# A change to a kernel

A Trainium2 kernel in Tile. Each change is traced through the code before it is run; then its result is given, and at the end why.

## The inputs

From the reference program:

~~~python
D_MODEL = 1024
BATCH = 1
SEQ = 1024
DEPTH = 2
HEAD_DIM = 64
N_HEADS = D_MODEL // HEAD_DIM
HEADS_A = 3 * N_HEADS // 8
HEADS_B = N_HEADS // 4
KV_HEADS_B = HEADS_B // 2
HEADS_C = N_HEADS - HEADS_A - HEADS_B
DILATED_PAIRS = ((128, 1), (512, 4), (2048, 16))
WINDOW_B = 128
MLSTM_CHUNK = 64
CONV_WIDTH = 5
FORGET_BIAS_LO = 3.0
FORGET_BIAS_HI = 6.0
N_BUCKETS = 32
REL_MAX_DIST = 1024
D_FF = -(-8 * D_MODEL // (3 * 256)) * 256
PLE_DIM = 256
EPS = 1e-6
NEG = -1e30
COL_SIZES = (HEADS_A * HEAD_DIM,) * 3 + (HEADS_B * HEAD_DIM, KV_HEADS_B * HEAD_DIM, KV_HEADS_B * HEAD_DIM) + (HEADS_C * HEAD_DIM,) * 4 + (4 * HEADS_C,)
D_IN = sum(COL_SIZES)
kernel_name = "hybrid_dilated_swa_mlstm_encoder"
_drawn_inputs = setup_inputs
def setup_inputs(seed: int = 0) -> dict:
    key = jax.random.key(seed)
    ks = jax.random.split(key, 16)
    f32 = jnp.float32
    def nrm(k, shape, s):
        return jax.random.normal(k, shape, f32) * s
    fb = jnp.linspace(FORGET_BIAS_LO, FORGET_BIAS_HI, HEADS_C, dtype=f32)
    zb = jnp.zeros((HEADS_C,), f32)
    return {
        'x': nrm(ks[0], (BATCH, SEQ, D_MODEL), 1.0),
        'p': nrm(ks[1], (DEPTH, BATCH, SEQ, PLE_DIM), 1.0),
        'rel_bias': nrm(ks[2], (N_BUCKETS, HEADS_A + HEADS_B), 0.2),
        'attn_norm': 1.0 + nrm(ks[3], (DEPTH, D_MODEL), 0.05),
        'w_in': nrm(ks[4], (DEPTH, D_MODEL, D_IN), D_MODEL ** -0.5),
        'qk_conv': nrm(ks[5], (DEPTH, CONV_WIDTH, 2 * HEADS_C * HEAD_DIM), CONV_WIDTH ** -0.5),
        'gate_bias': jnp.concatenate([zb, fb, zb, fb])[None] + nrm(ks[6], (DEPTH, 4 * HEADS_C), 0.1),
        'sink_logits': nrm(ks[7], (DEPTH, HEADS_B), 0.5),
        'mlstm_norm': 1.0 + nrm(ks[8], (DEPTH, HEADS_C * HEAD_DIM), 0.05),
        'w_out': nrm(ks[9], (DEPTH, D_MODEL, D_MODEL), D_MODEL ** -0.5),
        'ffn_norm': 1.0 + nrm(ks[10], (DEPTH, D_MODEL), 0.05),
        'w_up': nrm(ks[11], (DEPTH, D_MODEL, 2 * D_FF), D_MODEL ** -0.5),
        'w_down': nrm(ks[12], (DEPTH, D_FF, D_MODEL), D_FF ** -0.5),
        'ple_proj': nrm(ks[13], (DEPTH, PLE_DIM, D_MODEL), PLE_DIM ** -0.5),
        'ple_gate': nrm(ks[14], (DEPTH, D_MODEL, D_MODEL), D_MODEL ** -0.5),
        'final_norm': 1.0 + nrm(ks[15], (D_MODEL,), 0.05),
    }
def setup_inputs(seed=0):
    import zlib
    import numpy as np
    out = dict(_drawn_inputs(seed))
    spreads = {}
    factors = {'sink_logits': 64.0, 'rel_bias': 2.682}
    for name, (base, spread) in spreads.items():
        noise = np.random.default_rng([zlib.crc32(name.encode()), seed]).standard_normal(out[name].shape)
        drawn = base * np.exp(spread * noise) if base else spread * noise
        out[name] = __import__('jax').numpy.asarray(drawn.astype(out[name].dtype))
    for name, factor in factors.items():
        out[name] = (out[name] * factor).astype(out[name].dtype)
    return out
~~~

## The kernel

This version passes the check below. Parts that the changes do not touch are left out, as marked.

~~~python
import math
from contextlib import ExitStack
import numpy as np
import concourse.bass as bass
import concourse.tile as tile
from concourse import bacc as _bacc
from concourse import mybir
from concourse._compat import with_exitstack
from concourse.bass_utils import run_bass_kernel_spmd
from concourse.masks import make_identity
F32 = mybir.dt.float32
F32R = mybir.dt.float32r
AF = mybir.ActivationFunctionType
OP = mybir.AluOpType
AX = mybir.AxisListType
PSUM = bass.MemoryType.PSUM
DRAM = bass.MemoryType.DRAM
P = 128
S = 1024
D = 1024
DEPTH = 2
HD = 64
HA, HB, HC = 6, 4, 6
DFF = 2816
NFF = DFF // P
PLE = 256
NB = 32
EPS = 1e-6
NEG = -1e30
KT = D // P
NCH = S // P
GROUPS = ((64, 1, 1), (64, 4, 1), (128, 8, 2), (128, 1, 1))
FFN_CHUNKS = (8, 6, 6, 2)
NHEAD = 2
NLATE = 2
NIN = 26
def ap_of(base, dims, offset):
    return bass.AP(base.tensor, base.offset + offset, dims)
def mix(*streams):
    live = [[0.0, i, g, rate] for i, (g, rate) in enumerate(streams)]
    now = 0.0
    while live:
        for s in sorted(live, key=lambda e: e[:2]):
            try:
                cost = next(s[2])
            except StopIteration:
                live.remove(s)
                break
            if cost is not None:
                now = max(now, s[0])
                s[0] += cost * s[3]
                break
            s[0] = max(s[0], now)
        else:
            raise RuntimeError("every stream waits for another")
def drain(g):
    for _ in g:
        pass
class Trunk:
    def __init__(self, ctx, tc, t):
        self.tc, self.nc, self.t = tc, tc.nc, t
        self.pinned = False
        ent = ctx.enter_context
        self.const = ent(tc.tile_pool(name="const", bufs=1))
        self.big = ent(tc.tile_pool(name="big", bufs=16))
        self.rhs = ent(tc.tile_pool(name="rhs", bufs=32))
        self.sm = ent(tc.tile_pool(name="sm", bufs=2))
        self.ps = ent(tc.tile_pool(name="ps", bufs=1, space=PSUM))
        self.dram = ent(tc.tile_pool(name="dram", bufs=1, space=DRAM))
        self.att = None
        self.n = 0
        self.jobs = []
        self.njob = 0
        self.idma = 0
        self.isplit = 0
        self.wslot = self.slot
        self.beside = False
        self.weng = None
        self.spare = []
        self.ahead = 2
        self.raw = {}
        self.hl = {}
    def nm(self, s):
        self.n += 1
        return f"{s}{self.n}"
    def slot(self, s, dt=F32):
        return self.big.tile([P, S], dt, tag="s4", name=self.nm(s))
    def aslot(self, s, dt=F32):
        return self.att.tile([P, S], dt, tag="a4", name=self.nm(s), bufs=7)
    def half(self, s, dt=F32):
        return self.sm.tile([P, 512], dt, tag="s2", name=self.nm(s), bufs=10)
    def bank(self, s, tag="a"):
        return self.ps.tile([P, 512], F32, tag=tag, name=self.nm(s), bufs=6 if tag == "a" else 2)
    def pairs(self, n, s, pool=None):
        pool = pool or self.rhs
        return [[tuple(pool.tile([P, 512], F32R, tag="hl", name=self.nm(s)) for _ in range(2)) for _ in range(2)]
                for _ in range(n)]
    def split(self, pair, src, cs=slice(0, 512), eng=None):
        nc = self.nc
        hi, lo = pair
        self.pin(nc.scalar.copy(hi[:, cs], src))
        self.pin((eng or nc.vector).tensor_tensor(lo[:, cs], src, hi.bitcast(F32)[:, cs], OP.subtract))
    def pin(self, ins):
        if self.pinned:
            self.tc.keep_in_program_order(ins)
    def plan(self, shape, *srcs):
        self.jobs.append((shape, srcs))
    def load(self, j):
        nc = self.nc
        while self.idma < len(self.jobs):
            shape, srcs = self.jobs[self.idma]
            if self.idma > j + (self.ahead if len(srcs) == 1 else 1):
                break
            n = math.prod(shape)
            ws = []
            for src in srcs:
                w = self.slot("wr")
                dst = w[:, :n]
                if len(shape) == 2:
                    dst = dst.rearrange("p (f c) -> p f c", f=shape[0])
                nc.sync.dma_start(dst, src)
                ws.append(w)
            self.raw[self.idma] = ws, n
            self.idma += 1
    def fetch(self, j, further=1):
        self.load(j)
        while self.isplit < len(self.jobs) and self.isplit <= j + further:
            if len(self.jobs[self.isplit][1]) > 1:
                break
            (w,), n = self.raw.pop(self.isplit)
            hl = self.wslot("wh", F32R), self.wslot("wl", F32R)
            self.split(hl, w[:, :n], slice(0, n), self.weng)
            self.hl[self.isplit] = hl
            self.isplit += 1
    def factors(self, j, skip=0):
        nc = self.nc
        self.load(j)
        (a, b), _ = self.raw.pop(j)
        self.isplit = j + 1
        ops = self.hl[j] = []
        lo, hi = slice(0, 512), slice(512, 1024)
        def put(src):
            w = self.slot("wf", F32R)
            ops.append((w[:, lo], w[:, hi]))
            self.split(ops[-1], src)
        for cs in (lo, hi)[skip:]:
            put(a[:, cs])
            yield
        s1, s2 = (self.fs.tile([P, 512], F32, tag="s", name=self.nm("s")) for _ in range(2))
        nc.gpsimd.tensor_tensor(s1, b[:, lo], b[:, hi], OP.add)
        nc.gpsimd.tensor_tensor(s2, s1, a[:, lo], OP.subtract)
        put(s2)
        yield
        put(s1)
        yield
        nc.gpsimd.tensor_tensor(s2, a[:, hi], s2, OP.subtract)
        put(s2)
        yield
        nc.gpsimd.tensor_tensor(s1, a[:, lo], b[:, lo], OP.subtract)
        put(s1)
        yield
        put(b[:, hi])
    def take(self, further=1):
        j = self.njob
        self.njob += 1
        self.fetch(j, further)
        return self.hl.pop(j)
    def product(self, hl, rhs, hf, ps, c0=0):
        nc = self.nc
        hi, lo = hl
        n = len(rhs)
        for k, r in enumerate(rhs):
            rh, rl = r[hf]
            ks = slice(c0 + k * P, c0 + k * P + P)
            nc.tensor.matmul(ps, hi[:, ks], rh, start=k == 0, stop=False)
            nc.tensor.matmul(ps, hi[:, ks], rl, start=False, stop=False)
            nc.tensor.matmul(ps, lo[:, ks], rh, start=False, stop=k == n - 1)
            if k < n - 1:
                yield 650.0
    def dense(self, rhs, halves, *evacs, after=None, tag="d"):
        hls = [self.take(int(e is evacs[-1] and len(evacs) == 1)) for e in evacs]
        for hf in halves:
            for i, evac in enumerate(evacs):
                ps = self.bank("pd", tag)
                yield from self.product(hls[i], rhs, hf, ps)
                if after is not None:
                    after()
                    after = None
                evac(hf, slice(hf * 512, hf * 512 + 512), ps)
                yield 650.0
    def setup(self):
        nc, t, c = self.nc, self.t, self.const
        self.ident = c.tile([P, P], F32, name="ident")
        make_identity(nc, self.ident)
        one = self.half("one")[:, 0:P]
        nc.vector.memset(one, 1.0)
        self.ones = c.tile([P, P], F32R, name="ones")
        nc.vector.tensor_copy(self.ones, one)
        self.eps = c.tile([P, 1], F32, name="eps")
        nc.vector.memset(self.eps, EPS)
    def settings(self):
        nc, t, c = self.nc, self.t, self.const
        self.convw = c.tile([P, DEPTH, 6, 5], F32, name="convw")
        nc.sync.dma_start(self.convw, t["convw"])
        self.mnorm = c.tile([P, DEPTH, 3], F32, name="mnorm")
        nc.sync.dma_start(self.mnorm, t["mnorm"])
        nc.vector.tensor_scalar(self.mnorm, self.mnorm, 0.5, None, OP.mult)
        self.gbias = c.tile([64, DEPTH, 2], F32, name="gbias")
        nc.sync.dma_start(self.gbias, t["gbias"])
        self.sink = c.tile([P, DEPTH * HB], F32, name="sink")
        nc.sync.dma_start(self.sink, ap_of(t["sink"], [[0, P], [1, DEPTH * HB]], 0))
        self.nsink = c.tile([P, DEPTH * HB], F32, name="nsink")
        nc.vector.tensor_scalar(self.nsink, self.sink, -1.0, None, OP.mult)
    def tables(self):
        nc, t = self.nc, self.t
        n = 4 * (HA + HB)
        self.vecd = self.dram.tile([4, HA + HB, 512], F32, name="vecd")
        self.vrep = self.dram.tile([4, HA + HB, P, 512], F32, name="vrep")
        rb, oh, mk, rbr, ohr = (self.rhs.tile([P, 512], dt, tag="hl", name=self.nm("tb")) for dt in (F32, F32, F32, F32R, F32R))
        nc.sync.dma_start(oh, t["onehot"])
        nc.gpsimd.memset(rb[:, :n], 0.0)
        for g in range(4):
            nc.sync.dma_start(rb[g * NB : g * NB + NB, g * (HA + HB) : (g + 1) * (HA + HB)], t["rel_bias"])
        nc.sync.dma_start(mk[:n], t["bandmask"])
        nc.gpsimd.tensor_copy(ohr, oh)
        nc.vector.tensor_copy(rbr[:, :n], rb[:, :n])
        nc.vector.tensor_tensor(rbr[:, n : 2 * n], rb[:, :n], rbr[:, :n].bitcast(F32), OP.subtract)
        ps = self.bank("pv")
        for i in range(2):
            nc.tensor.matmul(ps[:n], rbr[:, i * n : i * n + n], ohr, start=i == 0, stop=i == 1)
        nc.vector.tensor_tensor(mk[:n], ps[:n], mk[:n], OP.add)
        nc.sync.dma_start(self.vecd.rearrange("g h c -> (g h) c"), mk[:n])
    def copies(self):
        nc = self.nc
        for g in range(4):
            h0, nh = (HA, HB) if g == 3 else (0, HA)
            nc.sync.dma_start(self.vrep[g, h0 : h0 + nh], ap_of(self.vecd, [[512, nh], [0, P], [1, 512]], (g * (HA + HB) + h0) * 512))
    def scratch(self):
        self.xd = self.dram.tile([KT, P, S], F32, name="xd")
        self.ud = self.dram.tile([3, S, HA * 66], F32, name="ud")
        self.yd = self.dram.tile([S, (HA + HC) * HD], F32, name="yd")
        self.sgd = self.dram.tile([3, P, S], F32, name="sgd")
        self.gd = self.dram.tile([NFF, P, S], F32, name="gd")
        self.md = self.dram.tile([64, S], F32, name="md")
        self.ad = self.dram.tile([64, NCH], F32, name="ad")
    def toeplitz(self, dst, g, h0, nh, width, shift, rows):
        src = ap_of(self.vrep, [[511, rows], [P * 512, nh], [1, width]], (g * (HA + HB) + h0) * P * 512 + shift)
        self.nc.sync.dma_start(dst, src)
    def squares(self, acc, xs, k):
        nc = self.nc
        a = acc[k % 2]
        if k < 2:
            nc.scalar.activation(a, xs, AF.Square)
        else:
            sq = self.half("sq")
            nc.scalar.activation(sq, xs, AF.Square)
            (nc.gpsimd if k in (2, 4) else nc.vector).tensor_tensor(a, a, sq, OP.add)
    def rsqrt(self, r, v, t, scale):
        nc = self.nc
        nc.scalar.activation(r, v, AF.Ln, scale=scale, bias=self.eps)
        nc.vector.tensor_scalar(t, v, -0.5 * scale, -0.5 * EPS, OP.mult, OP.add)
        nc.scalar.activation(r, r, AF.Exp, scale=-0.5)
        nc.vector.tensor_tensor(t, t, r, OP.mult)
        nc.vector.tensor_tensor(t, t, r, OP.mult)
        nc.vector.scalar_tensor_tensor(r, t, 1.5, r, OP.add, OP.mult)
    def logs(self):
        self.tc.keep_in_program_order(self.nc.scalar.preload_act_table_set("natural_log_exp_and_others"))
    def rstd(self, acc):
        nc = self.nc
        ps = self.bank("pn")
        for i, a in enumerate(acc):
            hl = self.half("ah", F32R), self.half("al", F32R)
            self.split(hl, a)
            nc.tensor.matmul(ps, self.ones, hl[0], start=i == 0, stop=False)
            nc.tensor.matmul(ps, self.ones, hl[1], start=False, stop=i == 1)
        r, t = self.half("rs"), self.half("rt")
        self.rsqrt(r, ps, t, 1.0 / D)
        return r
    def normalise(self, x, gi, acc, h, hf):
        return lambda: self.normed(x, gi, self.rstd(acc), h, hf)
    def normed(self, x, gi, r, h, hf):
        nc = self.nc
        cs = slice(hf * 512, hf * 512 + 512)
        for k in range(KT):
            y = self.half("ny")
            h[k][hf] = tuple(self.rhs.tile([P, 512], F32R, tag="hl", name=self.nm("h")) for _ in range(2))
            hi, lo = h[k][hf]
            nc.vector.scalar_tensor_tensor(y, x[k][:, cs], self.g[:, gi, k : k + 1], r, OP.mult, OP.mult)
            nc.scalar.copy(hi, y)
            if k % 2:
                nc.gpsimd.tensor_tensor(lo, y, hi.bitcast(F32), OP.subtract)
            else:
                nc.vector.tensor_tensor(lo, y, hi.bitcast(F32), OP.subtract)
    def ev_copy(self, dst, scale=None):
        nc = self.nc
        def f(hf, cs, ps):
            if self.r and self.beside:
                nc.scalar.copy(dst[:, cs], ps)
                nc.gpsimd.tensor_tensor(dst[:, cs], dst[:, cs], self.r[hf], OP.mult)
            elif self.r:
                nc.vector.scalar_tensor_tensor(dst[:, cs], ps, scale or 1.0, self.r[hf], OP.mult, OP.mult)
            elif scale is None:
                nc.scalar.copy(dst[:, cs], ps)
            else:
                nc.scalar.activation(dst[:, cs], ps, AF.Copy, scale=scale)
        return f
    def ev_parts(self, n, tls):
        def f(hf, cs, ps):
            s = 0.125 if n == "q" else 1.0
            if self.r:
                y = self.spare.pop() if self.spare else self.half("qk")
                self.nc.vector.scalar_tensor_tensor(y, ps, s, self.r[hf], OP.mult, OP.mult)
                ps, s = y, 1.0
            self.parts(n, tls, cs, ps, s)
        return f
# ... lines 316 to 329 left out
    def tokens(self, tl, g, T):
        if g == 0:
            return tl[:, T * P : T * P + P]
        if g == 1:
            return tl.rearrange("p (n r) -> p r n", r=4)[:, T // 2, (T % 2) * P : (T % 2) * P + P]
        return tl.rearrange("p (n r) -> p r n", r=8)[:, T, :]
    def values(self, vt, g, dst):
        nc = self.nc
        for i in range(2):
            ps = self.bank("pvt")
            for j in range(4):
                nc.tensor.transpose(ps[:, j * P : j * P + P], self.tokens(vt, g, 4 * i + j), self.ident)
            src = ps.rearrange("p (t h d) -> p t h d", t=4, h=2)
            if i:
                nc.scalar.copy(dst[:, 4:8, :, 0:64], src)
            else:
                nc.vector.tensor_copy(dst[:, 0:4, :, 0:64], src)
    def pipe(self, units, stages, lag):
        n = len(units)
        for i in range(n + lag[-1]):
            for s in range(len(stages) - 1, -1, -1):
                u = i - lag[s]
                if 0 <= u < n:
                    r = stages[s](units[u])
                    while r is None:
                        yield None
                        r = stages[s](units[u])
                    yield r
    def group_a(self, z):
# ... lines 359 to 361 left out
        def begin(p):
            va = self.att.tile([P, 3, NCH, 2, 65], F32, tag="va", name=self.nm("va"), bufs=2)
            nc.gpsimd.memset(va[:, :, :, :, 64:65], 1.0)
            vt = z.pop(("v", p))
            for g in range(3):
                self.values(vt, g, va[:, g])
            del vt
            b0, b1 = self.aslot("b"), self.aslot("b")
            self.toeplitz(b0[:, 0:512].rearrange("p (h w) -> p h w", h=2), 0, 2 * p, 2, 256, 191, P)
            bw = b0[:, 512:768].rearrange("p (h w) -> p h w", h=2)
# ... lines 372 to 374 left out
            self.toeplitz(b1[:, :768].rearrange("p (h w) -> p h w", h=2), 1, 2 * p, 2, 384, 127, P)
            st["b", p], st["v", p] = (b0, b1), va
        def bias(p, g, T, e):
            b0, b1 = st["b", p]
            if g == 0:
                return b0[:, 512 + e * P : 640 + e * P] if T == 7 else b0[:, e * 256 : e * 256 + 256]
            if g == 1:
                o = e * 384 + (0 if T % 2 else P)
                return b1[:, o : o + 256]
            return b0[:, 768 + e * P : 896 + e * P]
        def score(u):
            p, g, T = u
            cost = 0.0
            if g == 0 and T == 0:
                if ("k", p) not in z:
                    return None
# ... lines 391 to 393 left out
            us = self.sm.tile([P, 2, 66], F32, tag="us", name=self.nm("us"), bufs=6)
            wide = P if g == 2 or (g == 0 and T == 7) else 256
            pss = [self.bank("psc") for _ in range(2)]
            for i in range(2):
                for e in range(2):
# ... lines 399 to 401 left out
                    fl = dict(start=i == 0, stop=i == 1)
                    if g == 0 and T == 7:
                        nc.tensor.matmul(o[0:64], qt[:, 960:1024], kt[:, 896:1024], **fl)
                        nc.tensor.matmul(o[64:128], qt[:, 0:64].bitcast(F32), kt[:, 0:128].bitcast(F32), **fl)
# ... lines 406 to 418 left out
            st[u] = (pr, wide, us)
            if g == 2 and T == NCH - 1:
                z.pop(("q", p)), z.pop(("k", p)), st.pop(("b", p))
            return cost + 3.4 * wide
        def flip(u):
            pr, wide, us = st[u]
            pt = self.bank("ppt")
            n = 2 * wide
            for b in range(n // P):
                nc.tensor.transpose(pt[:, b * P : b * P + P], pr[:, b * P : b * P + P], self.ident)
            pT = self.half("pT")
            nc.scalar.copy(pT[:, :wide], pt[:, :wide])
            nc.vector.tensor_copy(pT[:, wide:n], pt[:, wide:n])
            st[u] = (pT, wide, us)
            return 109.0 * (n // P)
        def weigh(u):
            p, g, T = u
            pT, wide, us = st.pop(u)
            va = st["v", p][:, g]
            po = self.bank("po")
            for e in range(2):
                o = po[:, e * 65 : e * 65 + 65]
                w0 = e * wide
                if g == 0 and T == 7:
                    nc.tensor.matmul(o[0:64], pT[:, w0 : w0 + 64], va[:, 7, e, :], start=True, stop=True)
                    nc.tensor.matmul(o[64:128], pT[:, w0 + 64 : w0 + 128], va[:, 0, e, :], start=True, stop=True)
                elif g == 2:
                    nc.tensor.matmul(o, pT[:, w0 : w0 + P], va[:, T, e, :], start=True, stop=True)
                else:
                    t0 = T if g == 0 else (T // 2) * 2
                    nc.tensor.matmul(o, pT[:, w0 : w0 + P], va[:, t0, e, :], start=True, stop=False)
                    nc.tensor.matmul(o, pT[:, w0 + P : w0 + 256], va[:, t0 + 1, e, :], start=False, stop=True)
            nc.vector.tensor_copy(us[:, :, 0:65], po[:, :130].rearrange("p (e d) -> p e d", e=2))
            flat = us.rearrange("p e d -> p (e d)")
            ud = self.ud[g][:, p * 132 : p * 132 + 132]
            if g == 0 and T < 7:
                nc.sync.dma_start(ud[64 + T * P : 192 + T * P], flat)
            elif g == 0:
# ... lines 457 to 460 left out
            else:
                nc.sync.dma_start(ud.rearrange("(n r) c -> r n c", r=8)[T], flat)
            if g == 2 and T == NCH - 1:
                st.pop(("v", p))
            return 213.0 * 2 * (wide // P)
        yield from self.pipe(units, (score, flip, weigh), (0, 2, 4))
    def combine_a(self):
        nc = self.nc
        def join(T, w, u):
            nc.vector.reciprocal(w[:, 3], u[:, :, 64])
            y = self.half("ya")
            nc.vector.tensor_tensor(y[:, :384].rearrange("p (h d) -> p h d", d=HD), u[:, :, 0:64],
                                    w[:, 3].unsqueeze(2).broadcast_to([P, HA, HD]), OP.mult)
            nc.sync.dma_start(self.yd[T * P : T * P + P, 0:384], y[:, :384])
        last = None
        for T in range(NCH):
# ... lines 477 to 482 left out
            w = self.sm.tile([P, 4, HA], F32, tag="w3", name=self.nm("w3"))
# ... lines 484 to 498 left out
    def group_b(self, li, z, yT):
# ... lines 500 to 502 left out
        def begin():
            n = NCH * 2 * 65
            tile = self.att.tile([P, 3 * n], F32, tag="va", name=self.nm("va"), bufs=2)
            bs = [tile[:, n + i * 768 : n + i * 768 + 768] for i in range(2)]
            for i in range(2):
                self.toeplitz(bs[i].rearrange("p (h w) -> p h w", h=2), 3, HA + 2 * i, 2, 384, 127, P)
            va = tile[:, :n].rearrange("p (t h d) -> p t h d", t=NCH, h=2)
            nc.gpsimd.memset(va[:, :, :, 64:65], 1.0)
            more = self.att.tile([P, 3, S], F32R, tag="va", name=self.nm("qk"), bufs=2)
            room = [more[:, i] for i in range(3)] + [self.aslot("qk", F32R) for _ in range(3)]
            room += [self.slot("qk", F32R) for _ in range(2)]
            kb, qb = z.pop("kb"), [z.pop("qb0"), z.pop("qb1")]
            st["k"], st["q"] = room[:2], [room[2:5], room[5:8]]
            for hf in range(2):
                cs = slice(hf * 512, hf * 512 + 512)
                self.parts("k", st["k"], cs, kb[:, cs])
                for a, tls in zip(qb, st["q"]):
                    self.parts("q", tls, cs, a[:, cs])
            self.values(z.pop("vb"), 0, va)
            st["b"], st["v"] = bs, va
        def span(T):
            t0 = max(T - 1, 0)
            return t0, min(T + 2, NCH) - t0
        def score(u):
# ... lines 527 to 531 left out
            if h == 0:
                st["m", T] = self.sm.tile([P, HB], F32, tag="mb", name=self.nm("mb"), bufs=4)
# ... lines 534 to 536 left out
            n = nt * P
            ps = self.bank("psc")
            q, k = st["q"][h % 2], st["k"][h // 2]
            ts, ks = slice(T * P, T * P + P), slice(t0 * P, t0 * P + n)
# ... lines 541 to 549 left out
        def flip(u):
# ... lines 551 to 553 left out
            pr = st[u]
            pt = self.bank("ppt")
            for b in range(nt):
                nc.tensor.transpose(pt[:, b * P : b * P + P], pr[:, b * P : b * P + P], self.ident)
# ... lines 558 to 564 left out
        def weigh(u):
# ... lines 566 to 568 left out
            if h == 0:
                st["o", T] = self.bank("po")
            po = st["o", T]
            o = po[:, h * 65 : h * 65 + 65]
# ... lines 573 to 586 left out
        def turn(u):
# ... lines 588 to 590 left out
            y = st.pop(("y", T))
            pt = self.bank("pyt")
            for f in range(2):
                nc.tensor.transpose(pt[:, f * P : f * P + P], y[:, f * P : f * P + P], self.ident)
            cs = slice((T % 4) * P, (T % 4) * P + P)
            for f in range(2):
                self.split(yT[6 + f][T // 4], pt[:, f * P : f * P + P], cs)
            if T == NCH // 2 - 1:
                z["y0"] = True
            return 218.0
        yield from self.pipe(units, (score, flip, weigh, turn), (0, 2, 4, 7))
    def turn(self, li, yT):
        nc = self.nc
        for i in range(2):
# ... lines 605 to 611 left out
            for f in range(6):
                if f >= 3:
                    sg = self.half("sg")
                    nc.sync.dma_start(sg, self.sgd[f - 3][:, i * 512 : i * 512 + 512])
                pt = self.bank("pyt")
                for j in range(4):
                    nc.tensor.transpose(pt[:, j * P : j * P + P], ys[j][:, f * P : f * P + P], self.ident)
                if f >= 3:
                    nc.vector.scalar_tensor_tensor(sg, pt, self.mnorm[:, li, f - 3 : f - 2], sg, OP.mult, OP.mult)
                    self.split(yT[f][i], sg)
                else:
                    self.split(yT[f][i], pt)
                yield 436.0
    def conv(self, li, j, z):
# ... lines 626 to 638 left out
    def gates(self, li, ig, fg):
        nc = self.nc
        R = 64
# ... lines 642 to 659 left out
            def v(x):
                return x[rr] if st == 1 else x[rr, ::-1]
# ... lines 662 to 664 left out
        ex = self.sm.tile([64, 3, NCH], F32, tag="gex", name=self.nm("gex"), bufs=1)
# ... lines 666 to 687 left out
        self.cols = self.sm.tile([P, NCH, 4, 2, HC], F32, tag="cols", name=self.nm("cols"), bufs=1)
        for i, q in enumerate((q1, q2)):
            for n in range(2):
                ps = self.bank("pgc")
                for c in range(4):
                    nc.tensor.transpose(ps[:, c * P : c * P + P], q[:, (4 * n + c) * P : (4 * n + c) * P + P], self.ident)
# ... lines 694 to 697 left out
        self.alt = self.sm.tile([P, 2, 3, NCH], F32, tag="alt", name=self.nm("alt"), bufs=1)
# ... lines 699 to 701 left out
    def group_c(self, li, va, q, k):
        nc = self.nc
        cols = self.cols
        self.rc = self.sm.tile([P, NCH, HC], F32, tag="rc", name=self.nm("rc"), bufs=1)
        st = self.att.tile([P, NCH, 3, 2, 65], F32, tag="va", name=self.nm("cst"), bufs=2)
        nc.gpsimd.memset(st[:, 0, :, 0], 0.0)
        nc.gpsimd.memset(st[:, NCH - 1, :, 1], 0.0)
        def local(c, d):
            pk = self.bank("pk")
            for f in range(3):
                nc.tensor.transpose(pk[:, f * P : f * P + P], k[f][:, c * P : c * P + P], self.ident)
            ke = self.half("ke")
            nc.vector.tensor_tensor(ke[:, :384].rearrange("p (h d) -> p h d", d=HD), pk[:, :384].rearrange("p (h d) -> p h d", d=HD),
                                    cols[:, c, 1, d].unsqueeze(2).broadcast_to([P, HC, HD]), OP.mult)
            return ke
        def advance(c, d, ke):
            pl = self.bank("pl")
            for p in range(3):
                nc.tensor.matmul(pl[:, p * 130 : p * 130 + 130], ke[:, p * P : p * P + P],
                                 va[:, p, c].rearrange("p h d -> p (h d)"), start=True, stop=True)
            n = c + 1 - 2 * d
            new, old = st[:, n, :, d], st[:, c, :, d]
            nc.vector.tensor_tensor(new, old, self.alt[:, d, :, c : c + 1].broadcast_to([P, 3, 65]), OP.mult)
            pv = pl[:, :390].rearrange("p (a e x) -> p a e x", a=3, e=2)
            for o in range(2):
                hp = slice(o * 64, o * 64 + 64)
                nc.vector.tensor_tensor(new[hp], new[hp], pv[hp, :, o], OP.add)
        steps = [(c if d == 0 else NCH - 1 - c, d) for c in range(NCH - 1) for d in range(2)]
        pend = []
        for s in steps:
            pend.append((s, local(*s)))
            yield 330.0
            if len(pend) > 2:
                (c, d), ke = pend.pop(0)
                advance(c, d, ke)
# ... lines 737 to 741 left out
        def decay(c):
            e = [self.aslot("ee")[:, : HC * P].rearrange("p (h t) -> p h t", t=P) for _ in range(2)]
            for d in range(2):
                sg = 1 - 2 * d
                nc.sync.dma_start(e[d], ap_of(self.md, [[0, P], [S, HC], [1, P]], 32 * d * S + c * P))
                nc.vector.tensor_tensor(e[d], e[d], cols[:, c, 2, d].unsqueeze(2).broadcast_to([P, HC, P]), OP.add)
                nc.gpsimd.affine_select(out=e[d], in_=e[d], pattern=[[0, HC], [sg, P]], compare_op=OP.is_ge, fill=NEG,
                                        base=0, channel_multiplier=-sg)
                nc.scalar.activation(e[d], e[d], AF.Exp)
            keep["e", c] = e
            return 1.0
        def score(c):
            e = keep["e", c]
            cs = slice(c * P, c * P + P)
            for i in range(2):
                ps = self.bank("pss")
                hp = slice(i * 64, i * 64 + 64)
                for j in range(3):
                    nc.tensor.matmul(ps[:, j * P : j * P + P], k[j][hp, cs], q[j][hp, cs], start=True, stop=True)
                sv = ps[:, :384].rearrange("p (h t) -> p h t", t=P)
                for d in range(2):
                    ev = e[d][:, i::2]
                    nc.vector.scalar_tensor_tensor(ev, sv, 1.0 / 32, ev, OP.mult, OP.mult)
            it = self.aslot("it")[:, : HC * 130].rearrange("p (h d x) -> p h d x", d=2, x=65)
            for i in range(2):
                ps = self.bank("psi")
                hp = slice(i * 64, i * 64 + 64)
                for j in range(3):
# ... lines 770 to 777 left out
        def weigh(c):
            pt, it = keep.pop(("e", c)), keep.pop(("p", c))
            for d in range(2):
                ps = self.bank("pso")
                for h in range(HC):
                    nc.tensor.matmul(ps[:, h * 65 : h * 65 + 65], pt[d][:, h], va[:, h // 2, c, h % 2, :], start=True, stop=True)
                nc.vector.tensor_tensor(it[:, :, d], it[:, :, d], ps[:, :390].rearrange("p (h x) -> p h x", h=HC), OP.add)
            den = self.sm.tile([P, HC, 2], F32, tag="den", name=self.nm("den"))
# ... lines 786 to 828 left out
    def mixers(self, li, h, after, yT, x):
# ... lines 830 to 832 left out
        def plain(*names, new=self.slot, after=None):
            evs, tls = [], {}
            for n in names:
                if n[0] in ("q", "k") and len(n) == 2 and n != "kb":
                    tls[n] = [new("z", F32R) for _ in range(3 if n[0] == "q" else 2)]
                    evs.append(self.ev_parts(n[0], tls[n]))
                else:
                    tls[n] = new("z")
                    evs.append(self.ev_copy(tls[n], 0.125 if n[0] == "q" else None))
            yield from self.dense(h, hs, *evs, after=after)
            z.update(tls)
        if self.r:
            spare = self.att.tile([P, 4, 512], F32, tag="va", name=self.nm("qk"), bufs=2)
            self.spare = [spare[:, i] for i in range(4)]
        drain(plain(("v", 0), ("q", 0), ("k", 0), new=self.aslot, after=after))
        def project():
            ig, fg = self.slot("ig"), self.slot("fg")
            def evg(hf, cs, ps):
                for dst, p0 in ((ig, 0), (fg, 64)):
                    if self.r:
                        nc.vector.tensor_tensor(dst[0:64, cs], ps[p0 : p0 + 64], self.r[hf][p0 : p0 + 64], OP.mult)
                    else:
                        nc.scalar.copy(dst[0:64, cs], ps[p0 : p0 + 64])
# ... lines 856 to 858 left out
            for p in (1, 2):
                for n in "vqk":
                    yield from plain((n, p), new=self.aslot if p == 2 and n != "v" else self.slot)
            while ("q", 2) in z and ("v", 2) in z:
                yield None
            vc = self.att.tile([P, 3, NCH, 2, 65], F32, tag="va", name=self.nm("vc"), bufs=2)
# ... lines 865 to 880 left out
                def evo(hf, cs, ps):
                    if self.r:
                        nc.vector.tensor_tensor(tl[:, cs], ps, self.r[hf], OP.mult)
                        ps = tl[:, cs]
                    nc.scalar.activation(tl[:, cs], ps, AF.Tanh, scale=0.5)
                    nc.vector.tensor_scalar(tl[:, cs], tl[:, cs], 1.0, None, OP.add)
                    nc.sync.dma_start(self.sgd[j][:, cs], tl[:, cs])
# ... lines 888 to 892 left out
        def side():
            while "gates" not in z:
                yield None
            yield from self.gates(li, *z.pop("gates"))
            z["cols"] = True
            while "ua" not in z:
                yield None
            yield from self.combine_a()
        def attend():
            yield from self.group_a(z)
            z["ua"] = True
            while "qc" not in z or "cols" not in z:
                yield None
            yield from self.group_c(li, z["vc"], z["qc"], z["kc"])
            z["done"] = True
        mix((attend(), 0.85), (project(), 1.0), (side(), 1.0))
        for _ in range(KT):
            yT.append([tuple(self.rhs.tile([P, 512], F32R, tag="hl", name=self.nm("y")) for _ in range(2)) for _ in range(2)])
        drain(self.turn(li, yT))
        src = self.t["x"] if li == 0 else self.xd
        acc = self.half("acc"), self.half("acc")
        rt, norm, hl = {}, [], []
        def stream(f):
            xt = self.slot("x")
            nc.sync.dma_start(xt, src[f])
            x.append(xt)
        def add(f, hf, ps):
            cs = slice(hf * 512, hf * 512 + 512)
            nc.vector.tensor_tensor(x[f][:, cs], x[f][:, cs], ps, OP.add)
        def rest(f, hf, acc):
            cs = slice(hf * 512, hf * 512 + 512)
            ps = self.bank("pd")
            yield from self.product(hl[f // 4], yT[6:], hf, ps, (f % 4) * 256)
            add(f, hf, ps)
            nc.sync.dma_start(self.xd[f][:, cs], x[f][:, cs])
            self.squares(acc, x[f][:, cs], f)
            yield 650.0
        def first():
# ... lines 931 to 933 left out
            late = []
            self.wslot = self.aslot
            for f in range(KT - NLATE, KT):
                stream(f)
                late.append(self.take(int(f < KT - 1)))
            self.wslot = self.slot
            hl.extend((self.take(), self.take(0)))
            def lates(hf):
                for i, w in enumerate(late):
                    ps = self.bank("pd", "d")
                    yield from self.product(w, yT[:6], hf, ps)
                    add(KT - NLATE + i, hf, ps)
                    yield 650.0
                    for _ in range(2):
                        if norm:
                            next(norm[0], None)
# ... lines 950 to 959 left out
    def layer(self, li, h, after):
        nc, t, tc = self.nc, self.t, self.tc
        yT, x = [], []
        with tc.tile_pool(name=f"att{li}", bufs=1) as self.att:
            acc, rt, norm, rest = self.mixers(li, h, after, yT, x)
        fill = self.factors(self.njob)
        next(fill), next(fill)
        acc = self.half("acc"), self.half("acc")
        for f in range(KT):
            drain(rest(f, 1, acc))
            next(norm, None)
        drain(norm)
        del yT, rest
        with tc.tile_pool(name=f"fs{li}", bufs=2) as self.fs, tc.tile_pool(name=f"ffn{li}", bufs=24) as gp:
            return self.feed(li, x, acc, rt, gp, fill)
    def right(self, x, gi, r, rt, gp=None):
        nc = self.nc
        r = r()
        hf = int(gp is not None)
# ... lines 979 to 981 left out
        def put(name, src, k, pool=self.rhs, eng=nc.vector):
            hi, lo = (pool.tile([P, 512], F32R, tag="hl", name=self.nm("r")) for _ in range(2))
            nc.scalar.copy(hi, src)
            eng.tensor_tensor(lo, src, hi.bitcast(F32), OP.subtract)
            rt.setdefault(name, []).append((hi, lo))
        def norm(k):
            xs = x[k][:, cs]
            nc.vector.scalar_tensor_tensor(xs, xs, self.g[:, gi, k : k + 1], r, OP.mult, OP.mult)
# ... lines 990 to 1015 left out
    def part(self, w, right):
        nc = self.nc
        hi, lo = w
        ps = self.bank("pd")
        for k, (rh, rl) in enumerate(right):
            ks = slice(k * P, k * P + P)
            nc.tensor.matmul(ps, hi[:, ks], rh, start=k == 0, stop=False)
            nc.tensor.matmul(ps, hi[:, ks], rl, start=False, stop=False)
            nc.tensor.matmul(ps, lo[:, ks], rh, start=False, stop=k == KT // 2 - 1)
        return ps
    def silu(self, g):
        self.tc.keep_in_program_order(self.nc.scalar.activation(g, g, AF.Silu))
    def head(self, ps):
        nc = self.nc
        g, u = self.half("g"), self.half("g")
        nc.scalar.copy(u, ps[0])
        nc.vector.tensor_tensor(g, u, ps[1], OP.add)
        return g, u
# ... lines 1034 to 1046 left out
        ps = self.part(ops[3], rt["t3"])
# ... lines 1048 to 1051 left out
        for hf, (g, t) in enumerate(((g0, u), (g1, v))):
# ... lines 1053 to 1055 left out
    def feed(self, li, x, acc, rt, gp, fill):
        nc, t = self.nc, self.t
        hs = (0, 1)
        j0, after = self.njob, None
        self.njob += NFF
        ps = [self.part(w, rt[n]) for w, n in zip(self.hl[j0], ("b11", "b21"))]
        r = self.rstd(acc)
        heads = [self.head(ps)]
        for f in range(1, 1 + NHEAD):
            ops = []
            for cs in (slice(0, 512), slice(512, 1024)):
                a, hi, lo = (gp.tile([P, 512], dt, tag="hl", name=self.nm("wf")) for dt in (F32, F32R, F32R))
                nc.sync.dma_start(a, t["w_up"][li, f, :, cs])
                self.split((hi, lo), a)
                ops.append((hi, lo))
            heads.append(self.head([self.part(w, rt[n]) for w, n in zip(ops, ("b11", "b21"))]))
# ... lines 1072 to 1075 left out
        for f in range(NFF):
            ops = self.hl.pop(j0 + f)
            fill = self.factors(j0 + f + 1, 2 * (f < NHEAD)) if f < NFF - 1 else iter(())
            if f <= NHEAD:
# ... lines 1080 to 1088 left out
        def gather(f, pool, gs):
            g = self.pairs(1, "g", pool)[0]
            for hf in hs:
                gr = self.half("gr")
                nc.sync.dma_start(gr, self.gd[f][:, hf * 512 : hf * 512 + 512])
                self.split(g[hf], gr)
            gs.append(g)
        f0, gs = 0, []
# ... lines 1097 to 1109 left out
                    def ev(hf, cs, ps):
                        nc.vector.tensor_tensor(x[o][:, cs], x[o][:, cs], ps, OP.add)
# ... lines 1112 to 1118 left out
        for k in range(PLE // P):
            for hf in hs:
                pr = self.half("pr")
                nc.sync.dma_start(pr, t["p"][li, k, :, hf * 512 : hf * 512 + 512])
                self.split(pp[k][hf], pr)
        pw = self.pairs(2, "pw", gp)
        for i in range(4):
            pr = self.half("pr")
            nc.sync.dma_start(pr.rearrange("p (f c) -> p f c", f=2), t["ple_proj"][li, 2 * i : 2 * i + 2].rearrange("f p c -> p f c"))
            self.split(pw[i // 2][i % 2], pr)
        xp = [[None, None] for _ in range(KT)]
        hl = [self.take(), self.take()]
        for hf in hs:
            cs = slice(hf * 512, hf * 512 + 512)
            for o in range(KT):
                ps = self.bank("pd")
                drain(self.product(hl[o // 4], gs, hf, ps, (o % 4) * 256))
                nc.vector.tensor_tensor(x[o][:, cs], x[o][:, cs], ps, OP.add)
                xp[o][hf] = tuple(self.rhs.tile([P, 512], F32R, tag="hl", name=self.nm("xp")) for _ in range(2))
                self.split(xp[o][hf], x[o][:, cs])
        del gs, hl
        hn = [[None, None] for _ in range(KT)]
        for hf in hs:
            acc = self.half("acc"), self.half("acc")
            cs = slice(hf * 512, hf * 512 + 512)
            for f in range(KT):
                pe = self.bank("pe")
                drain(self.product(pw[f // 4][(f // 2) % 2], pp, hf, pe, (f % 2) * 256))
                def ev(hf, cs, ps):
                    tg = self.half("tg")
                    nc.scalar.activation(tg, ps, AF.Tanh, scale=0.5)
                    if f == KT - 1:
                        self.logs()
                    nc.vector.scalar_tensor_tensor(tg, tg, 1.0, pe, OP.add, OP.mult)
                    nc.vector.scalar_tensor_tensor(x[f][:, cs], tg, 0.5, x[f][:, cs], OP.mult, OP.add)
                    self.squares(acc, x[f][:, cs], f)
                    if li < DEPTH - 1:
                        if hf:
                            nc.sync.dma_start(self.xd[f], x[f])
                drain(self.dense(xp, (hf,), ev))
            if li < DEPTH - 1:
                after = self.normalise(x, 2 * li + 2, acc, hn, hf)
                if hf == 0:
                    after()
            else:
                r = self.rstd(acc)
                for k in range(1, KT, 3):
                    nc.scalar.activation(x[k][:, cs], x[k][:, cs], AF.Copy, scale=self.g[:, 4, k : k + 1])
                for k in range(KT):
                    if k % 3 == 1:
                        nc.gpsimd.tensor_tensor(x[k][:, cs], x[k][:, cs], r, OP.mult)
                    else:
                        nc.vector.scalar_tensor_tensor(x[k][:, cs], x[k][:, cs], self.g[:, 4, k : k + 1], r, OP.mult, OP.mult)
                    nc.sync.dma_start(self.out[k, :, cs], x[k][:, cs])
        return hn, after
    def trunk(self, out):
        nc, t = self.nc, self.t
        self.out = out
        self.scratch()
        self.g = self.const.tile([P, 5, KT], F32, name="gains")
        nc.sync.dma_start(self.g, t["norms"])
        x = [self.slot("x") for _ in range(KT)]
        self.plan_all()
        self.load(-2)
        for hf in range(2):
            cs = slice(hf * 512, hf * 512 + 512)
            for k in range(KT):
                nc.sync.dma_start(x[k][:, cs], t["x"][k, :, cs])
            if hf == 0:
                self.setup()
                self.load(0)
        h = [[None, None] for _ in range(KT)]
        self.r = [None, None]
        def split(hf):
            cs = slice(hf * 512, hf * 512 + 512)
            last = None
            for k in range(KT):
                y = self.half("ny")
                self.pin(nc.vector.tensor_scalar(y, x[k][:, cs], self.g[:, 0, k : k + 1], None, OP.mult))
                if hf == k == 0:
                    self.fetch(-1)
                h[k][hf] = tuple(self.rhs.tile([P, 512], F32R, tag="hl", name=self.nm("h")) for _ in range(2))
                if last:
                    self.split(*last)
                last = h[k][hf], y, slice(0, 512), nc.gpsimd if k % 2 else nc.vector
            self.split(*last)
        def scale(hf):
            acc = self.half("acc"), self.half("acc")
            for k in range(KT):
                self.squares(acc, x[k][:, hf * 512 : hf * 512 + 512], k)
            self.r[hf] = self.rstd(acc)
        self.pinned = True
        split(0)
        def after():
            self.pinned = False
            self.settings()
            self.logs()
            scale(0)
            self.tables()
            split(1)
            scale(1)
            x.clear()
            self.copies()
        for li in range(DEPTH):
            h, after = self.layer(li, h, after)
            self.r = None
@with_exitstack
def trunk_kernel(ctx, tc, t, out):
    Trunk(ctx, tc, t).trunk(out)
def bucket_table():
    half_b = NB // 2
    exact = half_b // 2
    onehot = np.zeros((4, NB, 512), np.float32)
    mask = np.full((4, 512), NEG, np.float32)
    for g, (half, dil, step) in enumerate(GROUPS):
        for rel in range(-255, 256):
            if abs(rel) > half or rel % step:
                continue
            n = abs(rel * dil)
            large = exact + int(np.float32(np.log(np.float32(max(n, 1)) / np.float32(exact))) / math.log(1024 / exact) * (half_b - exact))
            b = (half_b if rel > 0 else 0) + (n if n < exact else min(large, half_b - 1))
            onehot[g, b, rel + 255] = 1.0
            mask[g, rel + 255] = 0.0
    return onehot, mask
def lay_weight(w):
    l, kk, ff = w.shape
    return np.ascontiguousarray(
        w.reshape(l, kk // P, P, ff // P, P).transpose(0, 3, 2, 1, 4).reshape(l, ff // P, P, kk))
def layout(x, p, rel_bias, attn_norm, w_in, qk_conv, gate_bias, sink_logits, mlstm_norm, w_out, ffn_norm, w_up, w_down,
           ple_proj, ple_gate, final_norm):
    a = lambda v: np.asarray(v, np.float32)
    x, p, w_in, gate_bias = a(x), a(p), a(w_in), a(gate_bias)
    qa, ka, va, qb, kb, vb, qc, kc, vc, oc, gc = np.split(w_in, np.cumsum([384, 384, 384, 256, 128, 128, 384, 384, 384, 384]), axis=2)
    qb = np.concatenate([qb[:, :, h * 64 : h * 64 + 64] for h in (0, 2, 1, 3)], axis=2)
    gw = np.zeros((DEPTH, D, P), np.float32)
    gb = np.zeros((64, DEPTH, 2), np.float32)
    for i, r in enumerate((0, 64, 32, 96)):
        gw[:, :, r : r + HC] = gc[:, :, i * HC : i * HC + HC]
        gb[r % 64 : r % 64 + HC, :, r // 64] = gate_bias[:, i * HC : i * HC + HC].T
    heads = [w[:, :, i * P : i * P + P] for i in range(3) for w in (va, qa, ka)]
    col = lambda v: a(v).reshape(-1, KT, P).transpose(2, 0, 1)
    an, fn = col(attn_norm), col(ffn_norm)
    onehot, mask = bucket_table()
    w_out = a(w_out)
    w_out = np.concatenate([w_out[:, 0:384], w_out[:, 640:1024], w_out[:, 384:640]], axis=1)
    return {
        "x": np.ascontiguousarray(x[0].T).reshape(KT, P, S),
        "p": np.ascontiguousarray(p[:, 0].transpose(0, 2, 1)).reshape(DEPTH, PLE // P, P, S),
        "rel_bias": a(rel_bias),
        "norms": np.ascontiguousarray(np.stack([an[:, 0], fn[:, 0], an[:, 1], fn[:, 1], col(final_norm)[:, 0]], axis=1)),
        "w_in": lay_weight(np.concatenate(
            heads[:3] + [gw] + heads[3:] + [vc, kc, qc, oc, vb, kb, qb], axis=2)),
        "convw": np.ascontiguousarray(a(qk_conv).reshape(DEPTH, 5, 6, P).transpose(3, 0, 2, 1)[:, :, [3, 4, 5, 0, 1, 2]]),
        "gbias": gb,
        "sink": a(sink_logits),
        "mnorm": np.ascontiguousarray(a(mlstm_norm).reshape(DEPTH, 3, P).transpose(2, 0, 1)),
        "w_out": lay_weight(w_out),
        "w_up": lay_weight(a(w_up)),
        "w_down": lay_weight(a(w_down)),
        "ple_proj": lay_weight(a(ple_proj)),
        "ple_gate": lay_weight(a(ple_gate)),
        "onehot": onehot.reshape(4 * NB, 512),
        "bandmask": np.repeat(mask, HA + HB, axis=0),
    }
def kernel(**inputs):
    arrays = layout(**inputs)
    nc = _bacc.Bacc("TRN2", target_bir_lowering=False, num_devices=1)
    t = {k: nc.dram_tensor(k, v.shape, mybir.dt.from_np(v.dtype), kind="ExternalInput").ap() for k, v in arrays.items()}
    out = nc.dram_tensor("out_0_dram", (KT, P, S), F32, kind="ExternalOutput").ap()
    with tile.TileContext(nc) as tc:
        trunk_kernel(tc, t, out)
    r = run_bass_kernel_spmd(nc, [arrays], core_ids=[0])
    y = np.asarray(r.results[0]["out_0_dram"])
    return np.ascontiguousarray(y.reshape(D, S).T).reshape(1, S, D)
~~~

## The check

Each version is built for the chip and then run in the instruction-level simulator with its race detector on. The run must end, and the outputs must be finite and agree with the reference within bounds. A version can fail by a data race, a semaphore race, a deadlock, NaN or inf, wrong values, a read of memory that it has not written, or a refusal by the build. The simulator fills memory that was never written with NaN and refuses most reads of bytes that still belong to an earlier tile. Tile gives a tile its slot at its first write; tiles of one tag take their slots in the order in which the code first writes them, while other ready work may be reordered; a deadlock over slots is found when the kernel is built. The race detector takes semaphore waits and drains, with what follows from them, as order. Queue order serves between TensorE's matmuls and transposes, except in the row-tile case below; on another engine it does not order a compute instruction's write after an earlier compute instruction's read, whatever the distance. It also counts as data races, when nothing orders them, two engines on one PSUM bank and 32-partition quadrant, reads included; two matmuls from different row tiles of one tiling mode into one bank and quadrant; and two Pool instructions in which different Q7 cores both read or both write the same 16 partitions, the cores being counted from each operand's start partition. A wait on an engine's compute instruction covers its earlier compute instructions. Most reads of SBUF or PSUM bytes last written under another tensor's name are refused, padding included.

## Change 1, to the kernel above

~~~diff
--- before.py
+++ after.py
@@ -77,7 +77,7 @@
         self.beside = False
         self.weng = None
         self.spare = []
-        self.ahead = 2
+        self.ahead = 1
         self.raw = {}
         self.hl = {}
     def nm(self, s):
@@ -181,7 +181,7 @@
         hls = [self.take(int(e is evacs[-1] and len(evacs) == 1)) for e in evacs]
         for hf in halves:
             for i, evac in enumerate(evacs):
-                ps = self.bank("pd", tag)
+                ps = self.bank("pd", "a" if len(evacs) == 3 and (i == 2 or hf) else tag)
                 yield from self.product(hls[i], rhs, hf, ps)
                 if after is not None:
                     after()
@@ -216,7 +216,10 @@
         n = 4 * (HA + HB)
         self.vecd = self.dram.tile([4, HA + HB, 512], F32, name="vecd")
         self.vrep = self.dram.tile([4, HA + HB, P, 512], F32, name="vrep")
-        rb, oh, mk, rbr, ohr = (self.rhs.tile([P, 512], dt, tag="hl", name=self.nm("tb")) for dt in (F32, F32, F32, F32R, F32R))
+        tb = self.att.tile([P, 3, 512], F32, tag="va", name=self.nm("tb"), bufs=2)
+        rb, oh, mk = (tb[:, i] for i in range(3))
+        tr = self.aslot("tr", F32R)
+        ohr, rbr = tr[:, 0:512], tr[:, 512:]
         nc.sync.dma_start(oh, t["onehot"])
         nc.gpsimd.memset(rb[:, :n], 0.0)
         for g in range(4):
@@ -1210,14 +1213,15 @@
         self.pinned = True
         split(0)
         def after():
+            split(1)
             self.pinned = False
-            self.settings()
             self.logs()
             scale(0)
+            self.settings()
             self.tables()
-            split(1)
             scale(1)
             x.clear()
+            self.ahead = 2
             self.copies()
         for li in range(DEPTH):
             h, after = self.layer(li, h, after)
~~~

### Trace

1. Hunks in order.
   - `self.ahead = 1`: prefetch depth of raw weights, tag `s4`, 16 slots.
   - `dense`: with three evacs, `i == 2` of half 0 and all of half 1 use PSUM tag `a` (6 banks) instead of `d` (2).
   - `tables`: five tiles leave `hl` (32 slots). `tb` goes to `va` (2 slots) and `tr` to `a4` (7 slots).
   - `after`: `split(1)` comes first and pinned, `settings` follows `scale(0)`, and `ahead` returns to 2.

2. Start-up loads.
   - `load(-2)` tests `0 > -2 + 1`, which is true, so it loads nothing.
   - `load(0)`, after the first half of x, loads jobs 0 and 1.
   - `fetch(-1)` in `split(0)` pops `raw[0]`. Is it there? Yes: `load(0)` ran in the hf 0 trip, before `split(0)`.
   - `plan_all` is left out; the first jobs are taken as one source each, which `(w,), n` needs anyway.

3. Does a pinned `split(1)` lock `s4`? All three `take` calls precede the product, so their splits come before `split(1)` in the pinned order.
   - First writes: x 8 slots, raw0 and raw1 (10), wh0/wl0 (12), raw2 from `load(1)` (13), wh1/wl1 (15), raw3 from `load(2)` (16), then wh2/wl2.
   - wh2 and wl2 take the slots of raw0 and raw1, whose readers are the splits of jobs 0 and 1, both earlier.
   - Live at wl2: 8 + raw2 + raw3 + 6 = 16, which just fits.
   - A depth of 2 would add raw4, making 17; wl2 would then need an x slot, whose reader in `split(1)` is pinned behind wl2. `ahead = 1` closes this, and `self.ahead = 2` comes only after the last reads of x are issued.

4. `hl`: `split(0)` takes 16 tiles and `split(1)` 16, so 32 of 32 are held by `h`. Tables left there would wait for `h`; they no longer use the pool. Both `ny` streams use the ten `s2` slots and are released by their own splits. Apart from its `sq` tiles, `scale(1)` uses one kept `r` plus two acc, four ah/al, rs and rt: 9 tiles against 10 slots, and not all of them are live together.

5. `va`: does `self.att` exist when `tables` runs? `after` is called from `dense` in `mixers`, inside `with tc.tile_pool(...) as self.att`. First writes are `tb`, then `spare` (the q evac, after `after()`), then va of pair 0. The third waits for `tb` to end with the DMA of `mk[:n]` into `vecd`, which depends on nothing later. `tb` is 6144 bytes against 12480 for `va`, so the slot does not grow.

6. `a4`: `tr` is first, then v (1), q (3), k (2): 7 of 7. Then `b0` waits for the two table matmuls and `b1` for the transposes of `vt`. The parts of `begin` left out cannot be checked, but printed `b0, b1` are the next two. `tr` is 4096 bytes, the slot's size. No cycle.

7. Operands of `tables`.
   - `oh` is written whole by DMA. `rb[:, :n]`, n = 40, is memset and then overwritten in four 32-partition blocks; all 128 rows are defined.
   - `mk[:n]` is filled by DMA, added to PSUM and stored; only those rows are read.
   - `ohr` is written whole by GpSimd, SBUF to SBUF. `rbr` columns 0:40 and 40:80 are written before the matmuls read 0:80.
   - The vector subtract has both inputs at partition 0. `bitcast` on a slice is also the form that `factors` passes to `split`. The 160-byte column offsets suit fp32.
   - `settings` writes constants that `scale`, `tables` and `rstd` do not read; `eps` and `ones` come from `setup`.

8. PSUM: can tag `a` lock? Order: pn of half 0, pv, pn of half 1, k half 0, v, q and k half 1. That is seven over six banks, so the last needs a bank that an earlier tile has released, such as the first pn's, which `rsqrt` releases.
   - The pn tiles need only x; pv needs only the table inputs; none needs a projection bank.
   - v and q of half 0 hold the two `d` banks until `r[0]`, which comes through tag `a`. `k` of half 0 is behind them in neither tag.
   - Six plus two is eight banks of 2 KiB, as the Trainium skill gives. Each product starts with `start=k == 0` on its own bank, so its bits are cleared there.
   - Three-evac calls in left-out lines, if any, remain unseen.

9. `logs` now follows the pinned copies of `split(1)` on ScalarE. Those copies wait for the second half of x and slots of `hl`, never for Ln or Exp, so the order has no loop. By the Trainium skill, copy is in every activation table set, so the preload's place changes no value. `scale(1)` still reads x before `x.clear()`; `split(1)` does not write x.

10. No fault was found. The arithmetic is unchanged, and the riskiest access is the write of wl2 into a full `s4`, closed by `self.ahead = 1` with exactly 16 live. Second is `tb` in `va`, closed by its last reader, the store to `vecd`. The forecast is a pass; the residue is hidden lines and the zero margin in `s4`.

Verdict before the run: it passes the check (chance of passing: 85 in 100).

### Result

The version passed the check.

## Why change 1 passed

A near version deadlocked:

~~~text
DeadlockException: Deadlock detected!
Tile gex2536_13002 (needed by I-13003, InstMemset from kernel.py::670) is waiting for a slot of tag 'gex' of pool 'sm' (bufs=1); all of that tag's slots are held by gex221_1020.
Tile wl51_193 (needed by I-195, InstTensorTensor from kernel.py::102) is waiting for a slot of tag 's4' of pool 'big' (bufs=16); all of that tag's slots are held by wh14_124, wh47_186, wh50_192, wl15_125, wl48_187, wr12_112, wr46_184, wr49_190, x1_81, x2_82, x3_83, x4_84, x5_85, x6_86, x7_87, x8_88.
If the tiles on a line above must be live at the same time, raise bufs= for their tag or give some of them another tag.
  line 1291, in kernel: with tile.TileContext(nc) as tc:
~~~

From that version to this one:

~~~diff
--- before.py
+++ after.py
@@ -78,5 +78,5 @@
         self.weng = None
         self.spare = []
-        self.ahead = 2
+        self.ahead = 1
         self.raw = {}
         self.hl = {}
@@ -1222,4 +1222,5 @@
             scale(1)
             x.clear()
+            self.ahead = 2
             self.copies()
         for li in range(DEPTH):
~~~

The tightest place is tag `s4` (16 slots) while the first three weights are split. Change 1 puts `split(1)` ahead of `self.pinned = False`, so its reads of x follow those weight splits in pinned order. The x slots therefore cannot free before the last `wl` is written.

With `self.ahead = 1`, `load(0)` brings jobs 0 and 1, and the takes of jobs 1 and 2 bring jobs 2 and 3. At the last `wl`, 8 x, 2 raw tiles and 6 `wh`/`wl` make exactly 16, because the raws of jobs 0 and 1 are already split.

With `self.ahead = 2`, job 4 is loaded too. The message lists x1 to x8, wr12, wr46, wr49 (jobs 2, 3, 4), wh14, wl15, wh47, wl48 and wh50. That is 16 holders, with wl51 needing a 17th slot. wr12 waits for wl51's own subtract, and the x tiles for reads that are pinned behind it. The `gex` line is likely a consequence.

The original kernel also had depth 2, but its `split(1)` stood after `self.pinned = False`; likely its free order let the x slots go. The deciding rule is that a tile gets its slot at first write and keeps it until its last access, read or write, has finished; the first half comes from the stated check, and the message lists the tiles that still hold the slots. The build stops there, so nothing reaches a chip.

The trace in hindsight. Step 3 decided it: its 17 live tiles at depth 2 are the 16 holders in the message and `wl51`, and its pinned x reads explain why no x slot frees. Recounts agree elsewhere: 32 of 32 in `hl`, 7 of 7 in `a4`, seven over six banks of tag `a`, and 6144 against 12480 bytes. The pass settles the open doubts about zero margin in `s4` and about hidden lines, for the checker. Step 2 rests on the unseen `plan_all` for single-source jobs; step 6 partly on unseen lines of `begin`; step 8 on there being no unseen three-evac calls.

To carry over. When a change pins reads that free pool slots behind writes that need slots of the same tag, count the live tiles at the tightest first write, prefetched raw tiles included, for the prefetch depth in force there.
